# A change to a kernel

A Trainium2 kernel in Tile. Each change is traced through the code before it is run; then its result is given, and at the end why.

## The inputs

From the reference program:

~~~python
D_MODEL = 2048
BATCH = 1
SEQ = 256
DEPTH = 1
CHUNK = 64
EPS = 1e-6
HALF_STEP = 0.5
D_FF = 5632
CONV_DIM = 1024
CONV_WIDTH = 31
RET_HEADS = 4
RET_QK_DIM = 256
RET_V_DIM = 512
RET_QK = RET_HEADS * RET_QK_DIM
RET_V = RET_HEADS * RET_V_DIM
ROPE_BASE = 10000.0
N_MOD_LAYER = 9
IN_COLS = 2 * CONV_DIM + 2 * RET_QK + 2 * RET_V + 2 * D_MODEL
kernel_name = "chunk_causal_conv_retention_hybrid"
_drawn_inputs = setup_inputs
def setup_inputs(seed: int = 0) -> dict:
    key = jax.random.key(seed)
    ks = iter(jax.random.split(key, 32))
    L, D = DEPTH, D_MODEL
    def w(shape, fan_in):
        return jax.random.normal(next(ks), shape, jnp.float32) * (fan_in ** -0.5)
    def gain(shape):
        return 1.0 + 0.05 * jax.random.normal(next(ks), shape, jnp.float32)
    def bias(shape):
        return 0.02 * jax.random.normal(next(ks), shape, jnp.float32)
    return {
        "x": jax.random.normal(next(ks), (BATCH, SEQ, D), jnp.float32),
        "c": jax.random.normal(next(ks), (BATCH, D), jnp.float32),
        "ada_w": w((L, D, N_MOD_LAYER * D), D),
        "ada_b": bias((L, N_MOD_LAYER * D)),
        "ffn1_norm": gain((L, D)),
        "ffn1_w1": w((L, D, D_FF), D),
        "ffn1_w3": w((L, D, D_FF), D),
        "ffn1_w2": w((L, D_FF, D), D_FF),
        "mix_norm": gain((L, D)),
        "w_in": w((L, D, IN_COLS), D),
        "conv_dw_w": w((L, CONV_WIDTH, CONV_DIM), CONV_WIDTH),
        "conv_dw_b": bias((L, CONV_DIM)),
        "conv_ln_g": gain((L, CONV_DIM)),
        "conv_ln_b": bias((L, CONV_DIM)),
        "conv_pw_w": w((L, CONV_DIM, D), CONV_DIM),
        "ret_gn_g": gain((L, RET_V)),
        "ret_gn_b": bias((L, RET_V)),
        "ret_w_o": w((L, RET_V, D), RET_V),
        "w_out": w((L, D, D), D),
        "ffn2_norm": gain((L, D)),
        "ffn2_w1": w((L, D, D_FF), D),
        "ffn2_w3": w((L, D, D_FF), D),
        "ffn2_w2": w((L, D_FF, D), D_FF),
        "final_norm": gain((D,)),
        "ada_f_w": w((D, 2 * D), D),
        "ada_f_b": bias((2 * D,)),
    }
def setup_inputs(seed=0):
    import zlib
    import numpy as np
    out = dict(_drawn_inputs(seed))
    spreads = {}
    factors = {'ffn1_norm': 2.854,
     'conv_dw_b': 8.0,
     'conv_ln_g': 5.811,
     'conv_ln_b': 34.281,
     'ret_gn_g': 4.753,
     'ret_gn_b': 30.437,
     'ffn2_norm': 3.407}
    for name, (base, spread) in spreads.items():
        noise = np.random.default_rng([zlib.crc32(name.encode()), seed]).standard_normal(out[name].shape)
        drawn = base * np.exp(spread * noise) if base else spread * noise
        out[name] = jnp.asarray(drawn.astype(out[name].dtype))
    for name, factor in factors.items():
        out[name] = (out[name] * factor).astype(out[name].dtype)
    return out
~~~

## The kernel

This version passes the check below. Parts that the changes do not touch are left out, as marked.

~~~python
from contextlib import ExitStack
import numpy as np
import concourse.bass as bass
import concourse.tile as tile
from concourse import mybir
from concourse._compat import with_exitstack
F32 = mybir.dt.float32
F32R = mybir.dt.float32r
BF16 = mybir.dt.bfloat16
AF = mybir.ActivationFunctionType
ALU = mybir.AluOpType
P = 128
T = 256
D = 2048
ND = D // P
CONV = 1024
NC = CONV // P
TAPS = 31
PAD = TAPS - 1
H = 4
QK = 256
VD = 512
CHUNK = 64
EPS = 1e-6
S0 = 6
SETS = 4
KCUTS = [[0, 1, 6, 11, 16], [0, 2, 6, 11, 16], [0, 3, 6, 11, 16], [0, 3, 6, 11, 16]]
PACE = 0.9, 0.5
RUN_UP = 6, 5, 8, 20
GROUPS = [28, 16]
WARM = 4, 12
RAW, HI, LO = 4, 5, 5
ADA_FFN1, ADA_GATES, ADA_OUT, ADA_FFN2 = 0.7, 0.35, 0.65, 0.35
TAPS_HEADS, TAPS_GATES = 3.8, 3.2
V_N1, V_NM, V_N2, V_NF = 0, 16, 32, 48
V_AB = 64
V_FB = V_AB + 9 * ND
V_DW = V_FB + 2 * ND
V_DB = V_DW + NC * TAPS
V_LG = V_DB + NC
V_LB = V_LG + NC
V_GG = V_LB + NC
V_GB = V_GG + ND
V_ALL = V_GB + ND
@with_exitstack
def hybrid_layer(ctx, tc, xT, c, vecs, rope, decay, adaT, w13, w13s, w13t, mixs, w2g, w_ab, w_qk, w_v, w_g,
                 w_gc, w_gr, w_pw, w_o, w_out, out):
    nc = tc.nc
    V = nc.vector
    A = nc.scalar
    PE = nc.tensor
    keep = ctx.enter_context(tc.tile_pool(name="keep", bufs=1))
    wp = ctx.enter_context(tc.tile_pool(name="wp", bufs=1))
    dram = ctx.enter_context(tc.tile_pool(name="dram", bufs=1, space=bass.MemoryType.DRAM))
    psum = ctx.enter_context(tc.tile_pool(name="psum", bufs=4, space=bass.MemoryType.PSUM))
    def sb(pool, shape, name, dt=F32, tag=None, bufs=None):
        return pool.tile(shape, dt, name=name, tag=tag or name, bufs=bufs)
    def bank(name="ps"):
        return psum.tile([P, 512], F32, name=name, tag="mm", bufs=8)
    crow = sb(keep, [1, D], "crow", tag="h")
    nc.sync.dma_start(crow, c)
    vec = sb(keep, [P, V_ALL], "vec")
    x = sb(keep, [P, ND, T], "x1", tag="x")
    x_away = dram.tile([P, ND, T], F32, name="x_away")
    pin = tc.keep_in_program_order
    def raw_load(src, n):
        r = wp.tile([P, 2048], F32, name="raw", tag="raw", bufs=RAW)
        nc.sync.dma_start(r[:, :n], src)
        return r
    def ada_load(j, t):
        return raw_load(adaT[(j * ND + t) * P:(j * ND + t + 1) * P, :], D)
    first = [ada_load(1, 0)]
    pin(nc.sync.dma_start(vec, vecs))
    for t in range(0, ND, 4):
        pin(nc.sync.dma_start(x[:, t:t + 4], xT[:, t:t + 4]))
    first.append(ada_load(0, 0))
    ones = sb(keep, [P, P], "ones")
    V.memset(ones, 1.0)
    spare = sb(keep, [P, T], "spare", BF16)
    V.memset(spare, 1.0)
    def run_up(n):
        ps = bank("run_up")
        for i in range(n):
            pin(PE.matmul(ps[:, 0:T], spare[:, 0:P], spare, start=True, stop=True, skip_group_check=True))
    cb = sb(keep, [P, D], "cb")
    def cb_part(u):
        ps = bank("cb_ps")
        pin(PE.matmul(ps, ones[0:1, :], crow[:, u * 512:(u + 1) * 512], start=True, stop=True))
        pin(A.activation(cb[:, u * 512:(u + 1) * 512], ps, AF.Silu))
    mod = sb(keep, [P, 11, ND], "mod")
    half_g = sb(keep, [P, 2, ND], "half_g")
    scale = sb(keep, [P, 4, ND], "scale")
    def apart(pool, name, n):
        if name not in set_apart:
            set_apart.add(name)
            nc.gpsimd.memset(pool.tile([P, n // 4], F32, name=name, tag=name, bufs=1), 0.0)
    set_apart = set()
    def ada_reduce(j, t, r):
        b = V_AB + j * ND + t
        tc.keep_in_program_order(V.tensor_tensor_reduce(r, r, cb, 1.0, vec[:, b:b + 1], op0=ALU.mult, op1=ALU.add,
                                                        accum_out=mod[:, j, t:t + 1]))
        if j in (2, 8):
            V.tensor_scalar(half_g[:, j // 8, t:t + 1], mod[:, j, t:t + 1], 0.5, None, op0=ALU.mult)
        elif j in SCALES:
            n, vn = SCALES[j]
            set_scale(n, j, vn, t, t + 1)
    def set_scale(n, j, vn, lo=0, hi=ND):
        V.scalar_tensor_tensor(out=scale[:, n, lo:hi], in0=mod[:, j, lo:hi], scalar=1.0,
                               in1=vec[:, vn + lo:vn + hi], op0=ALU.add, op1=ALU.mult)
    SCALES = {1: (0, V_N1), 4: (1, V_NM), 7: (2, V_N2), 10: (3, V_NF)}
    ada_todo = [(j, t) for j in (2, 4, 3, 5, 7, 6, 8, 10, 9) for t in range(ND)]
    credit = [0.0]
    ada_there = []
    def ada_ahead():
        if ada_todo:
            j, t = ada_todo.pop(0)
            ada_there.append((j, t, ada_load(j, t)))
    def ada_done():
        while ada_there:
            ada_reduce(*ada_there.pop(0))
    def ada_until(j, t=ND - 1):
        while (j, t) in ada_todo:
            ada_done()
            ada_ahead()
        if (j, t) in [e[:2] for e in ada_there]:
            ada_done()
# ... lines 127 to 129 left out
    later = []
    def after(n, fn):
        later.append([n, fn])
    def tick():
        ada_done()
        credit[0] += rate["ada"]
        if credit[0] >= 1.0:
            credit[0] -= 1.0
            ada_ahead()
        taps_credit[0] += rate["taps"]
        while taps_credit[0] >= 1.0:
            taps_credit[0] -= 1.0
            if taps:
                taps.pop(0)()
        due = []
        for e in later:
            e[0] -= 1
            if e[0] <= 0:
                due.append(e)
        for e in due:
            later.remove(e)
            e[1]()
    def flush_later():
        while later:
            later.sort(key=lambda e: e[0])
            later.pop(0)[1]()
    def prep(src, nk, w, ticks=True, pinned=False):
        n = nk * w
        r = raw_load(src, n)
        hk = (nk + 1) // 2
        got = []
        for k0 in range(0, nk, hk):
            k1 = min(nk, k0 + hk)
            c0, c1 = k0 * w, k1 * w
            apart(wp, "apart_w", 64)
            hi = wp.tile([P, 1024], F32R, name="hi", tag="hi", bufs=HI)
            i = A.copy(hi[:, :c1 - c0], r[:, c0:c1])
            if pinned:
                pin(i)
            lo = wp.tile([P, 1024], F32R, name="lo", tag="lo", bufs=LO)
            apart(wp, "apart_s", 192)
            V.tensor_tensor(lo[:, :c1 - c0], r[:, c0:c1], hi[:, :c1 - c0].bitcast(F32), op=ALU.subtract)
            for k in range(k0, k1):
                b = slice((k - k0) * w, (k - k0 + 1) * w)
                got.append((hi[:, b], lo[:, b], hi))
        if ticks:
            tick()
        return got
    def mm3(o, st, mv, start, stop, skip=False):
        PE.matmul(o, st[0], mv[0], start=start, stop=False, skip_group_check=skip)
        PE.matmul(o, st[0], mv[1], start=False, stop=False, skip_group_check=skip)
        PE.matmul(o, st[1], mv[0], start=False, stop=stop, skip_group_check=skip)
    def by_halves(o, st, mv, stop=False, skip=False):
        for c in (0, P):
            PE.matmul(o[:, c:c + P], st, mv[:, c:c + P], start=False, stop=stop, skip_group_check=skip)
    def gemm(o, w, mv, k0=0, k2=None, anew=False):
        n = len(w)
        if k2 is None:
            k2 = n
        while k0 < k2:
# ... lines 190 to 201 left out
            k0 = k1
    def pair(ws, mv, anew=False):
        ps = bank()
        for u in range(2):
            gemm(ps[:, u * T:(u + 1) * T], ws[u](), mv, anew=anew and u == 0)
        return ps
    def two(ps):
        return ps.rearrange("p (u t) -> p u t", u=2)
    eps = sb(keep, [P, 1], "eps")
    V.memset(eps, EPS)
    idle = sb(keep, [P, 1], "idle")
    ssq = sb(keep, [P, 2, T], "ssq")
    def table(f, seen):
        return A.activation(idle, seen, f, bias=eps[:, 0:1], scale=0.0)
    def warm(n, mv):
        ps = bank("warm")
        for i in range(n):
            PE.matmul(ps[:, 0:P], ones, mv[:, 0:P], start=True, stop=True, skip_group_check=True)
    def rstd_from(sums, n, name, pin=lambda i: i):
        y = sb(keep, [P, T], name + "_y", tag="rs_y")
        w = sb(keep, [P, T], name + "_w", tag="rs_w")
        r = sb(keep, [P, T], name + "_r", tag="rs_r")
        pin(A.activation(y, sums, AF.Abs_reciprocal_sqrt, bias=eps[:, 0:1], scale=1.0 / n))
        pin(V.tensor_scalar(w, sums, -0.5 / n, -0.5 * EPS, op0=ALU.mult, op1=ALU.add))
        pin(V.tensor_tensor(w, w, y, op=ALU.mult))
        pin(V.tensor_tensor(w, w, y, op=ALU.mult))
        pin(V.scalar_tensor_tensor(out=r, in0=w, scalar=1.5, in1=y, op0=ALU.add, op1=ALU.mult))
        return r
    def partition_sums(parts, name):
        ps = bank(name)[:, 0:T]
        for i, p in enumerate(parts):
            PE.matmul(ps, ones, p, start=i == 0, stop=i == len(parts) - 1)
        return ps
    def new_h():
        return sb(keep, [P, ND, 2, T], "h", F32R)
    def bc(r, n):
        return r.unsqueeze(1).to_broadcast([P, n, T])
    def squares(pool, t, tag="sq", bufs=1):
        if t == 0:
            A.activation(ssq, x[:, 0:2], AF.Square)
        else:
            sq = sb(pool, [P, 2, T], "sq", tag=tag, bufs=bufs)
            A.activation(sq, x[:, t:t + 2], AF.Square)
            V.tensor_tensor(ssq, ssq, sq, op=ALU.add)
    class Stream:
        def __init__(self, pool, gate, tags=("sq", "sq1")):
            self.pool, self.gate, self.tags = pool, gate, tags
        def into_x(self, t, ps):
            V.scalar_tensor_tensor(out=x[:, t], in0=ps, scalar=self.gate[:, t:t + 1], in1=x[:, t],
                                   op0=ALU.mult, op1=ALU.add)
        def add(self, t, ps, last=True, store=False):
            for u in range(2):
                self.into_x(t + u, ps[:, u * T:(u + 1) * T])
            if last:
                squares(self.pool, t, self.tags[0])
            if store:
                nc.scalar.dma_start(x_away[:, t:t + 2], x[:, t:t + 2])
        def finish(self, ws, mv, name, store=False, more=True):
            t = ND - 2
            sq = [sb(self.pool, [P, T], "sq1", tag=self.tags[1], bufs=2) for _ in range(2)]
            ps = bank()[:, 0:T]
            gemm(ps, ws[0](), mv)
            V.tensor_tensor(ssq[:, 0], ssq[:, 0], ssq[:, 1], op=ALU.add)
            self.into_x(t, ps)
            A.activation(sq[0], x[:, t], AF.Square)
            V.tensor_tensor(sq[0], sq[0], ssq[:, 0], op=ALU.add)
            ps, sums = bank()[:, 0:T], bank(name)[:, 0:T]
            w = ws[1]()
            gemm(ps, w, mv, 0, len(w) // 2)
            PE.matmul(sums, ones, sq[0], start=True, stop=False)
            gemm(ps, w, mv, len(w) // 2)
            self.into_x(t + 1, ps)
            V.tensor_tensor(sq[1], x[:, t + 1], x[:, t + 1], op=ALU.mult)
            if more:
                warm(WARM[0], ones)
            PE.matmul(sums, ones, sq[1], start=False, stop=True)
            if more:
                warm(WARM[1], sq[1])
            if store:
                nc.scalar.dma_start(x_away[:, t:t + 2], x[:, t:t + 2])
            return rstd_from(sums, D, name)
    def modulated(pool, dst, t, r, n, j, between=None, spare="s"):
        a = sb(pool, [P, T], "xr", tag="g", bufs=2)
        V.tensor_tensor(a, x[:, t], r, op=ALU.mult)
        if between:
            between()
        if t < 2:
            A.activation(dst[:, t, 0], a, AF.Identity, bias=mod[:, j, t:t + 1], scale=scale[:, n, t:t + 1])
            f = sb(pool, [P, T], "hf", tag=spare, bufs=4 if spare == "s" else 1)
            V.tensor_scalar(f, a, scale[:, n, t:t + 1], mod[:, j, t:t + 1], op0=ALU.mult, op1=ALU.add)
            V.tensor_tensor(dst[:, t, 1], f, dst[:, t, 0].bitcast(F32), op=ALU.subtract)
            return
        A.activation(a, a, AF.Identity, bias=mod[:, j, t:t + 1], scale=scale[:, n, t:t + 1])
        A.copy(dst[:, t, 0], a)
        V.tensor_tensor(dst[:, t, 1], a, dst[:, t, 0].bitcast(F32), op=ALU.subtract)
    def normed(pool, r, n, j, spare="s"):
        dst = new_h()
        for t in range(ND):
            modulated(pool, dst, t, r, n, j, spare=spare)
        return [dst[:, t] for t in range(ND)]
    def across_first(w, h, banks):
        for b0 in range(0, 2 * S0, S0):
            for half in range(3):
                for b in range(b0, b0 + S0):
                    pin(PE.matmul(banks[b // 2][:, b % 2 * T:(b % 2 + 1) * T], w[b][half // 2], h[:, half % 2],
                                  start=b % 2 == 0 and half == 0, stop=False, skip_group_check=True))
    def across(w, h, banks, start, stop, anew=False):
        for b in range(2 * S0):
            o = banks[b // 2][:, b % 2 * T:(b % 2 + 1) * T]
            if anew and b == 0:
                PE.matmul(o, w[b][0], h[:, 0], start=start, stop=False, skip_group_check=True)
                by_halves(o, w[b][0], h[:, 1], skip=True)
                by_halves(o, w[b][1], h[:, 0], stop, True)
                continue
            mm3(o, w[b], (h[:, 0], h[:, 1]), start and b % 2 == 0, stop, skip=True)
    def prep_first(src, between):
        n = S0 * P
        r = raw_load(src, 2 * n)
        his, los = [], []
        for u in range(2):
            apart(wp, "apart_w", 64)
            his.append(wp.tile([P, 1024], F32R, name="hi", tag="hi", bufs=HI))
            pin(A.copy(his[u][:, :n], r[:, u * n:(u + 1) * n]))
            los.append(wp.tile([P, 1024], F32R, name="lo", tag="lo", bufs=LO))
            apart(wp, "apart_s", 192)
        between()
        for u in range(2):
            pin(V.tensor_tensor(los[u][:, :n], r[:, u * n:(u + 1) * n], his[u][:, :n].bitcast(F32), op=ALU.subtract))
        return [(his[u][:, b * P:(b + 1) * P], los[u][:, b * P:(b + 1) * P], his[u]) for u in range(2) for b in range(S0)]
    def side_by_side(srcs, h, ks, banks, ticks=True):
        for i, k in enumerate(ks):
            w = prep(srcs[k], 2 * S0, P, ticks)
            across(w, h[k], banks, i == 0, i == len(ks) - 1, i == 1)
    def hidden(pool, s):
        a = sb(pool, [P, T], "a", tag="s", bufs=4)
        A.activation(a, s[:, 0], AF.Silu)
        V.tensor_tensor(a, a, s[:, 1], op=ALU.mult)
        hl = sb(pool, [P, 2, T], "s2", F32R, tag="s2", bufs=GROUPS[0] + 1)
        A.copy(hl[:, 0], a)
        V.tensor_tensor(hl[:, 1], a, hl[:, 0].bitcast(F32), op=ALU.subtract)
        return hl
    def ffn(pool, i, h, s, store, name):
        f0 = 0
        for g, n in enumerate(GROUPS):
            last = g == len(GROUPS) - 1
            begun = f0 + len(s)
            for f in range(begun, f0 + n):
                ps = pair([lambda u=u: prep(w13[i, u, f], ND, P) for u in range(2)], h, f == begun)
                s.append(hidden(pool, two(ps)))
            st = Stream(pool, half_g[:, i])
            cuts = [0, n] if n <= ND else [0, n // 2, n]
            for t in range(0, ND, 2):
                if last and t == ND - 4:
                    table(AF.Abs_reciprocal_sqrt, x[:, t - 1, 0:1])
                    ada_until(9 if i else 3)
                    ada_done()
                    rate["ada"] = 0.0
                ada_until(8 if i else 2, t + 1)
                if last:
                    ada_until(10 if i else 4, t + 1)
                ws = [lambda u=u: [e for a, b in zip(cuts, cuts[1:])
                                   for e in prep(w2g[i][g][t + u, :, a * P:b * P], b - a, P)]
                      for u in range(2)]
                if last and t == ND - 2:
                    return st.finish(ws, s, name, store, i == 0)
                st.add(t, pair(ws, s, t == 0), last, last and store)
            f0 += n
            s = []
    with tc.tile_pool(name="ffn1", bufs=1) as pool:
        hh = new_h()
        sq = [sb(pool, [P, 2, T], "sq", tag="s2", bufs=GROUPS[0] + 1) for _ in range(0, ND, 2)]
        ps = bank("r0")[:, 0:T]
        def square(i, e):
            a = x[:, 2 * i:2 * i + 2]
            pin(A.activation(sq[i], a, AF.Square) if e is A else e.tensor_tensor(sq[i], a, a, op=ALU.mult))
        def join(i, j):
            pin(V.tensor_tensor(sq[i], sq[i], sq[j], op=ALU.add))
        def total(i):
            for u in range(2):
                pin(PE.matmul(ps, ones, sq[i][:, u], start=i == 0 and u == 0, stop=i == 6 and u == 1,
                              skip_group_check=True))
        run_up(RUN_UP[0])
        cb_part(0)
        cb_part(1)
        square(0, A)
        square(1, V)
        join(0, 1)
        cb_part(2)
        square(2, A)
        square(3, V)
        join(2, 3)
        join(0, 2)
        cb_part(3)
        run_up(RUN_UP[1])
        total(0)
        run_up(RUN_UP[2])
        for i in range(4, 8):
            square(i, A)
        pin(table(AF.Abs_reciprocal_sqrt, sq[7][:, 0, 0:1]))
        ada_reduce(1, 0, first[0])
        join(4, 5)
        total(4)
        join(6, 7)
        total(6)
        run_up(RUN_UP[3])
        ada_reduce(0, 0, first[1])
        r = rstd_from(ps, D, "r0", pin)
        h = [hh[:, t] for t in range(ND)]
        def unlock(half):
            t = half // 2
            if t == 0:
                if half:
                    modulated(pool, hh, t, r, 0, 0)
            elif half % 2 == 0:
                ada_reduce(1, t, ada_load(1, t))
            else:
                ada_reduce(0, t, ada_load(0, t))
                modulated(pool, hh, t, r, 0, 0)
        parts = [None] * (SETS * S0)
        s = [None] * (SETS * S0)
        locked = list(range(2 * ND))
        due = 0.0
        units = []
        for g in range(len(KCUTS[0]) - 1):
            units += [(st, k) for st in (range(SETS) if g % 2 == 0 else reversed(range(SETS)))
                      for k in range(KCUTS[st][g], KCUTS[st][g + 1])]
        visits = 0
        ahead = []
        for i, (st, k) in enumerate(units):
            while i and locked and (locked[0] <= 2 * k + 1 or due >= 1.0):
                due = max(0.0, due - 1.0)
                unlock(locked.pop(0))
            due += PACE[0] if i < 11 else PACE[1]
            begins = i == 0 or units[i - 1][0] != st
            ends = i == len(units) - 1 or units[i + 1][0] != st
            if begins:
                banks = [bank() for _ in range(S0)]
            visits += begins
            if i:
                across(ahead.pop() if ahead else prep(w13s[st, k], 2 * S0, P, False), h[k], banks, begins, ends,
                       begins and visits % 2 == 0)
            else:
                w = prep_first(w13s[0, 0], lambda: [unlock(locked.pop(0)) for _ in range(2)])
                ahead.append(prep(w13s[units[1]], 2 * S0, P, False, True))
                across_first(w, h[0], banks)
            for b in range(S0 if ends else 0):
                f = st * S0 + b
                o = two(banks[b])
                if parts[f] is None:
                    parts[f] = sb(pool, [P, 2, T], "part", tag="s2", bufs=GROUPS[0] + 1)
                    A.copy(parts[f], o)
                else:
                    V.tensor_tensor(parts[f], o, parts[f], op=ALU.add)
                if k == ND - 1:
                    s[f] = hidden(pool, parts[f])
        r = ffn(pool, 0, h, s, True, "r1")
        h = normed(pool, r, 1, 3)
    with tc.tile_pool(name="mix", bufs=1) as pool:
        y = sb(pool, [P, NC, PAD + T + 2], "y")
        V.memset(y[:, :, 0:PAD], 0.0)
        acc = sb(pool, [P, NC, T], "acc")
        og = sb(keep, [P, ND, T], "og", tag="x")
        def t512(name):
            return sb(pool, [P, 2, T], name, tag="t512", bufs=3)
        def glu(t, ps):
            g = sb(pool, [P, T], "g", bufs=2)
            A.activation(g, ps[:, T:], AF.Sigmoid)
            V.tensor_tensor(y[:, t, PAD:PAD + T], ps[:, 0:T], g, op=ALU.mult)
            dw = V_DW + t * TAPS
            def tap(k):
                if k == 0:
                    V.tensor_scalar(acc[:, t], y[:, t, 0:T], vec[:, dw:dw + 1], vec[:, V_DB + t:V_DB + t + 1],
                                    op0=ALU.mult, op1=ALU.add)
                else:
                    tc.keep_in_program_order(V.scalar_tensor_tensor(
                        out=acc[:, t], in0=y[:, t, k:k + T], scalar=vec[:, dw + k:dw + k + 1],
                        in1=acc[:, t], op0=ALU.mult, op1=ALU.add))
            taps.extend([lambda k=k: tap(k) for k in range(TAPS)])
        def normal(dst, n, name, done):
            a = sb(pool, [P, 2, T], name + "_a", tag="cs_a", bufs=1)
            V.tensor_tensor(a, dst[:, 0:2], dst[:, 2:4], op=ALU.add)
            for t in range(4, n, 2):
                V.tensor_tensor(a, a, dst[:, t:t + 2], op=ALU.add)
            def centre():
                m = sb(pool, [P, T], name + "_mean", tag="mean", bufs=1)
                A.activation(m, partition_sums([a[:, 0], a[:, 1]], name + "_m"), AF.Copy, scale=1.0 / (n * P))
                for t in range(0, n, 4):
                    V.tensor_tensor(dst[:, t:t + 4], dst[:, t:t + 4], bc(m, 4), op=ALU.subtract)
                b = sb(pool, [P, 2, T], name + "_b", tag="cs_a", bufs=1)
                A.activation(b, dst[:, 0:2], AF.Square)
                for t in range(2, n, 2):
                    q = sb(pool, [P, 2, T], name + "_q", tag="cs_q", bufs=1)
                    A.activation(q, dst[:, t:t + 2], AF.Square)
                    V.tensor_tensor(b, b, q, op=ALU.add)
                after(2, lambda: finish(b))
            def finish(b):
                r = rstd_from(partition_sums([b[:, 0], b[:, 1]], name + "_v"), n * P, name)
                for t in range(0, n, 4):
                    V.tensor_tensor(dst[:, t:t + 4], dst[:, t:t + 4], bc(r, 4), op=ALU.mult)
                done()
            after(2, centre)
        def gate(src, t):
            return pair([lambda u=u: prep(src[t + u], ND, P) for u in range(2)], h, t == 8)
        z = []
        def conv_out():
            rate["ada"] = ADA_OUT
            zs = [sb(pool, [P, NC // 2, 2, T], f"z{i}", F32R, tag="y" if i == 0 else "z1") for i in range(2)]
            for t in range(NC):
                zt = zs[t // 4][:, t % 4]
                A.activation(acc[:, t], acc[:, t], AF.Identity, bias=vec[:, V_LB + t:V_LB + t + 1],
                             scale=vec[:, V_LG + t:V_LG + t + 1])
                g = sb(pool, [P, T], "g", bufs=2)
                A.activation(g, acc[:, t], AF.Sigmoid)
                V.tensor_tensor(acc[:, t], acc[:, t], g, op=ALU.mult)
                A.copy(zt[:, 0], acc[:, t])
                V.tensor_tensor(zt[:, 1], acc[:, t], zt[:, 0].bitcast(F32), op=ALU.subtract)
                z.append(zt)
        with tc.tile_pool(name="mix1", bufs=1) as p1:
            cs = sb(p1, [P, 2, T], "cs")
            nc.sync.dma_start(cs, rope)
            def halves(src, name):
                hi = sb(p1, [P, 2, T], name + "_hi", F32R)
                lo = sb(p1, [P, 2, T], name + "_lo", F32R)
                A.copy(hi, src)
                V.tensor_tensor(lo, src, hi.bitcast(F32), op=ALU.subtract)
                return hi, lo
            def rotary(ps, name):
                a, b, f = t512("rot_a"), t512("rot_b"), t512("rot_f")
                V.tensor_tensor(a, two(ps), bc(cs[:, 0], 2), op=ALU.mult)
                V.tensor_tensor(b, two(ps), bc(cs[:, 1], 2), op=ALU.mult)
                V.tensor_tensor(f[:, 0], a[:, 0], b[:, 1], op=ALU.subtract)
                V.tensor_tensor(f[:, 1], b[:, 0], a[:, 1], op=ALU.add)
                return halves(f, name)
            def q_and_k(hd):
                got = []
                for which in range(2):
                    ps = pair([lambda u=u: prep(w_qk[which, hd, u], ND, P) for u in range(2)], h)
                    got.append(rotary(ps, "qk"[which]))
                return got
            def value(hd):
                banks = bank(), bank()
                for q in range(4):
                    w = prep(w_v[hd, q], 4, VD)
                    for k in range(4):
                        kt = q * 4 + k
                        for tb, b in enumerate(banks):
                            ts = slice(tb * P, (tb + 1) * P)
                            mm3(b, (h[kt][:, 0, ts], h[kt][:, 1, ts]), w[k], kt == 0, kt == ND - 1)
                hi = sb(p1, [P, 2, VD], "v_hi", F32R)
                lo = sb(p1, [P, 2, VD], "v_lo", F32R)
                for tb, b in enumerate(banks):
                    A.copy(hi[:, tb], b)
                    V.tensor_tensor(lo[:, tb], b, hi[:, tb].bitcast(F32), op=ALU.subtract)
                return hi, lo
            def scores(hd, qk):
                (q_hi, q_lo), (k_hi, k_lo) = qk
                dm = sb(p1, [P, 2, T], "dm", bufs=2)
                nc.sync.dma_start(dm, decay[hd])
                ps = bank()
                for m in range(2):
                    ms = slice(m * P, (m + 1) * P)
                    for d in range(2):
                        mm3(ps[:, m * T:(m + 1) * T], (k_hi[:, d, ms], k_lo[:, d, ms]),
                            (q_hi[:, d], q_lo[:, d]), d == 0, d == 1)
                apart(p1, "apart_p", 192)
                sc = t512("sc")
                V.tensor_tensor(sc, two(ps), dm, op=ALU.mult)
                return halves(sc, "p")
            def outputs(hd, v, p):
                oh = og[:, hd * 4:(hd + 1) * 4]
                for e in range(0, 4, 2):
                    ps = bank()
                    for u in range(2):
                        es = slice((e + u) * P, (e + u + 1) * P)
                        for m in range(2):
                            mm3(ps[:, u * T:(u + 1) * T], (v[0][:, m, es], v[1][:, m, es]),
                                (p[0][:, m], p[1][:, m]), m == 0, m == 1)
                    A.copy(oh[:, e:e + 2], two(ps))
                def gain():
                    for e in range(4):
                        t = hd * 4 + e
                        A.activation(oh[:, e], oh[:, e], AF.Identity, bias=vec[:, V_GB + t:V_GB + t + 1],
                                     scale=vec[:, V_GG + t:V_GG + t + 1])
                normal(oh, 4, f"gn{hd}", gain)
            rate["ada"] = 0.0
            banks = [bank() for _ in range(S0)]
            side_by_side(mixs, h, range(ND), banks)
            rate["taps"] = TAPS_HEADS
            qk = [rotary(banks[0], "q")]
            apart(p1, "apart_k", 64)
            qk.append(rotary(banks[1], "k"))
            for t in range(S0 - 2):
                glu(t, banks[2 + t])
            v = value(0)
            for hd in range(H):
                p = scores(hd, qk)
                if hd == 0:
                    for t in range(S0 - 2, NC):
                        glu(t, pair([lambda u=u: prep(w_ab[u, t], ND, P) for u in range(2)], h))
                if hd < H - 1:
                    qk = q_and_k(hd + 1)
                else:
                    ps_g = gate(w_g, 0)
                outputs(hd, v, p)
                if hd < H - 1:
                    v = value(hd + 1)
        with tc.tile_pool(name="mix2", bufs=1) as p2:
            r2 = sb(p2, [P, ND, 2, T], "r2", F32R)
            rate["ada"] = ADA_GATES
            rate["taps"] = TAPS_GATES
            def halved(dst, t, src):
                A.copy(dst[:, t:t + 2, 0], src)
                V.tensor_tensor(dst[:, t:t + 2, 1], src, dst[:, t:t + 2, 0].bitcast(F32), op=ALU.subtract)
# ... lines 615 to 671 left out
    with tc.tile_pool(name="ffn2", bufs=1) as pool:
        rate["ada"] = ADA_FFN2
        banks = [bank() for _ in range(S0)]
# ... lines 675 to 687 left out
def _blocks(w):
    k, n = w.shape
    return np.ascontiguousarray(
        w.reshape(k // P, P, n // P, P).transpose(2, 1, 0, 3).reshape(n // P, P, k))
def _cols(v):
    return np.asarray(v).reshape(-1, P).T
def _rope():
    inv = 10000.0 ** (-np.arange(0, QK, 2, dtype=np.float32) / np.float32(QK))
    ang = np.arange(T, dtype=np.float32)[None, :] * inv.astype(np.float32)[:, None]
    return np.stack([np.cos(ang), np.sin(ang)], axis=1).astype(np.float32)
def _decay():
    i = np.arange(T)
    far = np.abs(i[:, None] - i[None, :]).astype(np.float64)
    seen = (i[:, None] // CHUNK) <= (i[None, :] // CHUNK)
    out = []
    for hd in range(H):
        g = np.log(1.0 - 2.0 ** (-5.0 - hd))
        m = np.where(seen, np.exp(far * g), 0.0) * QK ** -0.5
        out.append(m.reshape(2, P, T).transpose(1, 0, 2))
    return np.ascontiguousarray(np.stack(out).astype(np.float32))
def kernel(**inputs):
# ... lines 709 to 725 left out
    first = w13[0, :, :SETS * S0].reshape(2, SETS, S0, P, ND, P)
    arrays["w13s"] = con(first.transpose(1, 4, 3, 2, 0, 5).reshape(SETS, ND, P, 2 * S0 * P))
    first = w13[1, :, :S0].reshape(2, S0, P, ND, P)
# ... lines 729 to 742 left out
    first = np.concatenate([w_in[cut[1]:cut[1] + 2], w_in[cut[2]:cut[2] + 2],
                            w_in[:2 * NC].reshape(2, NC, P, D)[:, :n].transpose(1, 0, 2, 3).reshape(2 * n, P, D)])
# ... lines 745 to 753 left out
    ap = {n: nc.dram_tensor(f"in_{n}", v.shape, mybir.dt.from_np(v.dtype), kind="ExternalInput").ap()
          for n, v in arrays.items()}
    out = nc.dram_tensor("out_0", (P, ND, T), F32, kind="ExternalOutput").ap()
# ... lines 757 to 763 left out
~~~

## The check

Each version is built for the chip and then run in the instruction-level simulator with its race detector on. The run must end, and the outputs must be finite and agree with the reference within bounds. A version can fail by a data race, a semaphore race, a deadlock, NaN or inf, wrong values, a read of memory that it has not written, or a refusal by the build. The simulator fills memory that was never written with NaN and refuses most reads of bytes that still belong to an earlier tile. Tile gives a tile its slot at its first write; tiles of one tag take their slots in the order in which the code first writes them, while other ready work may be reordered; a deadlock over slots is found when the kernel is built. The race detector takes semaphore waits and drains, with what follows from them, as order. Queue order serves between TensorE's matmuls and transposes, except in the row-tile case below; on another engine it does not order a compute instruction's write after an earlier compute instruction's read, whatever the distance. It also counts as data races, when nothing orders them, two engines on one PSUM bank and 32-partition quadrant, reads included; two matmuls from different row tiles of one tiling mode into one bank and quadrant; and two Pool instructions in which different Q7 cores both read or both write the same 16 partitions, the cores being counted from each operand's start partition. A wait on an engine's compute instruction covers its earlier compute instructions. Most reads of SBUF or PSUM bytes last written under another tensor's name are refused, padding included.

## Change 1, to the kernel above

~~~diff
--- before.py
+++ after.py
@@ -24,13 +24,14 @@
 EPS = 1e-6
 S0 = 6
 SETS = 4
-KCUTS = [[0, 1, 6, 11, 16], [0, 2, 6, 11, 16], [0, 3, 6, 11, 16], [0, 3, 6, 11, 16]]
-PACE = 0.9, 0.5
-RUN_UP = 6, 5, 8, 20
+VISITS = [(0, 0, 1), (1, 0, 1), (2, 0, 2), (3, 0, 3), (0, 1, 4), (1, 1, 5), (2, 2, 6), (3, 3, 8), (0, 4, 9), (1, 5, 11),
+          (2, 6, 12), (3, 8, 16), (0, 9, 16), (1, 11, 16), (2, 12, 16)]
+PACE = 0.65
+RUN_UP = 15, 3, 24
 GROUPS = [28, 16]
 WARM = 4, 12
 RAW, HI, LO = 4, 5, 5
-ADA_FFN1, ADA_GATES, ADA_OUT, ADA_FFN2 = 0.7, 0.35, 0.65, 0.35
+ADA_FFN1, ADA_GATES, ADA_OUT, ADA_FFN2 = 0.55, 0.45, 0.65, 0.35
 TAPS_HEADS, TAPS_GATES = 3.8, 3.2
 V_N1, V_NM, V_N2, V_NF = 0, 16, 32, 48
 V_AB = 64
@@ -57,35 +58,41 @@
         return pool.tile(shape, dt, name=name, tag=tag or name, bufs=bufs)
     def bank(name="ps"):
         return psum.tile([P, 512], F32, name=name, tag="mm", bufs=8)
-    crow = sb(keep, [1, D], "crow", tag="h")
-    nc.sync.dma_start(crow, c)
+    pin = tc.keep_in_program_order
+    ones = sb(keep, [P, P], "ones")
+    spare = sb(keep, [P, T], "spare", BF16)
+    V.memset(spare, 1.0)
+    cpad = sb(keep, [P, D], "cpad", tag="h")
+    V.memset(cpad, 0.0)
+    pin(nc.sync.dma_start(cpad[0:1, :], c))
+    V.memset(ones, 1.0)
     vec = sb(keep, [P, V_ALL], "vec")
     x = sb(keep, [P, ND, T], "x1", tag="x")
     x_away = dram.tile([P, ND, T], F32, name="x_away")
-    pin = tc.keep_in_program_order
-    def raw_load(src, n):
+    def raw_load(src, n, pieces=1):
         r = wp.tile([P, 2048], F32, name="raw", tag="raw", bufs=RAW)
-        nc.sync.dma_start(r[:, :n], src)
+        for u in range(pieces):
+            k = slice(u * n // pieces, (u + 1) * n // pieces)
+            nc.sync.dma_start(r[:, k], src[:, k])
         return r
-    def ada_load(j, t):
-        return raw_load(adaT[(j * ND + t) * P:(j * ND + t + 1) * P, :], D)
+    def ada_load(j, t, pieces=1):
+        return raw_load(adaT[(j * ND + t) * P:(j * ND + t + 1) * P, :], D, pieces)
+    def x_load(t0, t1):
+        for t in range(t0, t1, 4):
+            pin(nc.sync.dma_start(x[:, t:t + 4], xT[:, t:t + 4]))
+    x_load(0, ND // 2)
+    pin(nc.sync.dma_start(vec[:, :V_DW], vecs[:, :V_DW]))
     first = [ada_load(1, 0)]
-    pin(nc.sync.dma_start(vec, vecs))
-    for t in range(0, ND, 4):
-        pin(nc.sync.dma_start(x[:, t:t + 4], xT[:, t:t + 4]))
-    first.append(ada_load(0, 0))
-    ones = sb(keep, [P, P], "ones")
-    V.memset(ones, 1.0)
-    spare = sb(keep, [P, T], "spare", BF16)
-    V.memset(spare, 1.0)
+    x_load(ND // 2, ND)
+    first.append(ada_load(0, 0, 2))
+    up = bank("run_up")
     def run_up(n):
-        ps = bank("run_up")
         for i in range(n):
-            pin(PE.matmul(ps[:, 0:T], spare[:, 0:P], spare, start=True, stop=True, skip_group_check=True))
+            pin(PE.matmul(up[:, 0:T], spare[:, 0:P], spare, start=True, stop=True, skip_group_check=True))
     cb = sb(keep, [P, D], "cb")
     def cb_part(u):
         ps = bank("cb_ps")
-        pin(PE.matmul(ps, ones[0:1, :], crow[:, u * 512:(u + 1) * 512], start=True, stop=True))
+        pin(PE.matmul(ps, ones, cpad[:, u * 512:(u + 1) * 512], start=True, stop=True))
         pin(A.activation(cb[:, u * 512:(u + 1) * 512], ps, AF.Silu))
     mod = sb(keep, [P, 11, ND], "mod")
     half_g = sb(keep, [P, 2, ND], "half_g")
@@ -95,10 +102,15 @@
             set_apart.add(name)
             nc.gpsimd.memset(pool.tile([P, n // 4], F32, name=name, tag=name, bufs=1), 0.0)
     set_apart = set()
+    half_sum = mod[:, 10, ND - 1:]
+    def ada_piece(j, t, r, piece=0, pieces=1):
+        b = V_AB + j * ND + t
+        k = slice(piece * D // pieces, (piece + 1) * D // pieces)
+        pin(V.tensor_tensor_reduce(r[:, k], r[:, k], cb[:, k], 1.0, half_sum if piece else vec[:, b:b + 1],
+                                   op0=ALU.mult, op1=ALU.add,
+                                   accum_out=half_sum if piece < pieces - 1 else mod[:, j, t:t + 1]))
     def ada_reduce(j, t, r):
-        b = V_AB + j * ND + t
-        tc.keep_in_program_order(V.tensor_tensor_reduce(r, r, cb, 1.0, vec[:, b:b + 1], op0=ALU.mult, op1=ALU.add,
-                                                        accum_out=mod[:, j, t:t + 1]))
+        ada_piece(j, t, r)
         if j in (2, 8):
             V.tensor_scalar(half_g[:, j // 8, t:t + 1], mod[:, j, t:t + 1], 0.5, None, op0=ALU.mult)
         elif j in SCALES:
@@ -223,8 +235,8 @@
         r = sb(keep, [P, T], name + "_r", tag="rs_r")
         pin(A.activation(y, sums, AF.Abs_reciprocal_sqrt, bias=eps[:, 0:1], scale=1.0 / n))
         pin(V.tensor_scalar(w, sums, -0.5 / n, -0.5 * EPS, op0=ALU.mult, op1=ALU.add))
-        pin(V.tensor_tensor(w, w, y, op=ALU.mult))
-        pin(V.tensor_tensor(w, w, y, op=ALU.mult))
+        pin(A.activation(r, y, AF.Square))
+        pin(V.tensor_tensor(w, w, r, op=ALU.mult))
         pin(V.scalar_tensor_tensor(out=r, in0=w, scalar=1.5, in1=y, op0=ALU.add, op1=ALU.mult))
         return r
     def partition_sums(parts, name):
@@ -300,23 +312,22 @@
             modulated(pool, dst, t, r, n, j, spare=spare)
         return [dst[:, t] for t in range(ND)]
     def across_first(w, h, banks):
-        for b0 in range(0, 2 * S0, S0):
-            for half in range(3):
-                for b in range(b0, b0 + S0):
-                    pin(PE.matmul(banks[b // 2][:, b % 2 * T:(b % 2 + 1) * T], w[b][half // 2], h[:, half % 2],
-                                  start=b % 2 == 0 and half == 0, stop=False, skip_group_check=True))
+        for half in range(3):
+            for b in range(2 * S0):
+                pin(PE.matmul(banks[b // 2][:, b % 2 * T:(b % 2 + 1) * T], w[b][half // 2], h[:, half % 2],
+                              start=b % 2 == 0 and half == 0, stop=False, skip_group_check=True))
     def across(w, h, banks, start, stop, anew=False):
         for b in range(2 * S0):
             o = banks[b // 2][:, b % 2 * T:(b % 2 + 1) * T]
             if anew and b == 0:
-                PE.matmul(o, w[b][0], h[:, 0], start=start, stop=False, skip_group_check=True)
-                by_halves(o, w[b][0], h[:, 1], skip=True)
-                by_halves(o, w[b][1], h[:, 0], stop, True)
+                for half in range(2):
+                    by_halves(o, w[b][0], h[:, half], skip=True)
+                PE.matmul(o, w[b][1], h[:, 0], start=False, stop=stop, skip_group_check=True)
                 continue
-            mm3(o, w[b], (h[:, 0], h[:, 1]), start and b % 2 == 0, stop, skip=True)
+            mm3(o, w[b], (h[:, 0], h[:, 1]), start and (stop or b % 2 == 0), stop, skip=True)
     def prep_first(src, between):
         n = S0 * P
-        r = raw_load(src, 2 * n)
+        r = raw_load(src, 2 * n, 2)
         his, los = [], []
         for u in range(2):
             apart(wp, "apart_w", 64)
@@ -370,7 +381,7 @@
     with tc.tile_pool(name="ffn1", bufs=1) as pool:
         hh = new_h()
         sq = [sb(pool, [P, 2, T], "sq", tag="s2", bufs=GROUPS[0] + 1) for _ in range(0, ND, 2)]
-        ps = bank("r0")[:, 0:T]
+        sums = bank("r0")[:, 0:T]
         def square(i, e):
             a = x[:, 2 * i:2 * i + 2]
             pin(A.activation(sq[i], a, AF.Square) if e is A else e.tensor_tensor(sq[i], a, a, op=ALU.mult))
@@ -378,34 +389,31 @@
             pin(V.tensor_tensor(sq[i], sq[i], sq[j], op=ALU.add))
         def total(i):
             for u in range(2):
-                pin(PE.matmul(ps, ones, sq[i][:, u], start=i == 0 and u == 0, stop=i == 6 and u == 1,
+                pin(PE.matmul(sums, ones, sq[i][:, u], start=i == 0 and u == 0, stop=i == 7 and u == 1,
                               skip_group_check=True))
         run_up(RUN_UP[0])
         cb_part(0)
-        cb_part(1)
         square(0, A)
         square(1, V)
+        cb_part(1)
         join(0, 1)
         cb_part(2)
         square(2, A)
         square(3, V)
+        cb_part(3)
         join(2, 3)
         join(0, 2)
-        cb_part(3)
-        run_up(RUN_UP[1])
+        pin(table(AF.Abs_reciprocal_sqrt, cb[:, D - 1:D]))
         total(0)
+        ada_reduce(1, 0, first[0])
+        for i in range(4, 8):
+            run_up(RUN_UP[1])
+            square(i, A)
+            total(i)
+        for u in range(2):
+            ada_piece(0, 0, first[1], u, 2)
+        r = rstd_from(sums, D, "r0", pin)
         run_up(RUN_UP[2])
-        for i in range(4, 8):
-            square(i, A)
-        pin(table(AF.Abs_reciprocal_sqrt, sq[7][:, 0, 0:1]))
-        ada_reduce(1, 0, first[0])
-        join(4, 5)
-        total(4)
-        join(6, 7)
-        total(6)
-        run_up(RUN_UP[3])
-        ada_reduce(0, 0, first[1])
-        r = rstd_from(ps, D, "r0", pin)
         h = [hh[:, t] for t in range(ND)]
         def unlock(half):
             t = half // 2
@@ -421,29 +429,30 @@
         s = [None] * (SETS * S0)
         locked = list(range(2 * ND))
         due = 0.0
-        units = []
-        for g in range(len(KCUTS[0]) - 1):
-            units += [(st, k) for st in (range(SETS) if g % 2 == 0 else reversed(range(SETS)))
-                      for k in range(KCUTS[st][g], KCUTS[st][g + 1])]
+        units = [(st, k) for st, k0, k1 in VISITS for k in range(k0, k1)]
         visits = 0
-        ahead = []
+        second = False
         for i, (st, k) in enumerate(units):
+            due += PACE
             while i and locked and (locked[0] <= 2 * k + 1 or due >= 1.0):
                 due = max(0.0, due - 1.0)
                 unlock(locked.pop(0))
-            due += PACE[0] if i < 11 else PACE[1]
             begins = i == 0 or units[i - 1][0] != st
             ends = i == len(units) - 1 or units[i + 1][0] != st
             if begins:
                 banks = [bank() for _ in range(S0)]
             visits += begins
-            if i:
-                across(ahead.pop() if ahead else prep(w13s[st, k], 2 * S0, P, False), h[k], banks, begins, ends,
-                       begins and visits % 2 == 0)
+            if not i:
+                w = prep_first(w13s[0, 0], lambda: [unlock(locked.pop(0)) for _ in range(2)])
+                nc.sync.dma_start(vec[:, V_DW:], vecs[:, V_DW:])
+                ahead = prep(w13s[units[1]], 2 * S0, P, False, True)
+                across_first(w, h[0], banks)
             else:
-                w = prep_first(w13s[0, 0], lambda: [unlock(locked.pop(0)) for _ in range(2)])
-                ahead.append(prep(w13s[units[1]], 2 * S0, P, False, True))
-                across_first(w, h[0], banks)
+                w, ahead = ahead or prep(w13s[st, k], 2 * S0, P, False), None
+                across(w, h[k], banks, begins, ends, second and visits % 2 == 0)
+            second = begins
+            if not locked:
+                tick()
             for b in range(S0 if ends else 0):
                 f = st * S0 + b
                 o = two(banks[b])
@@ -477,29 +486,38 @@
                         out=acc[:, t], in0=y[:, t, k:k + T], scalar=vec[:, dw + k:dw + k + 1],
                         in1=acc[:, t], op0=ALU.mult, op1=ALU.add))
             taps.extend([lambda k=k: tap(k) for k in range(TAPS)])
-        def normal(dst, n, name, done):
-            a = sb(pool, [P, 2, T], name + "_a", tag="cs_a", bufs=1)
-            V.tensor_tensor(a, dst[:, 0:2], dst[:, 2:4], op=ALU.add)
-            for t in range(4, n, 2):
-                V.tensor_tensor(a, a, dst[:, t:t + 2], op=ALU.add)
-            def centre():
+        def joined(b):
+            V.tensor_tensor(b[:, 0], b[:, 0], b[:, 1], op=ALU.add)
+            return [b[:, 0]]
+        def normal(dst, n, name, done, centred=False):
+            def mean():
+                a = sb(pool, [P, 2, T], name + "_a", tag="cs_a", bufs=1)
+                V.tensor_tensor(a, dst[:, 0:2], dst[:, 2:4], op=ALU.add)
+                for t in range(4, n, 2):
+                    V.tensor_tensor(a, a, dst[:, t:t + 2], op=ALU.add)
+                a = joined(a)
+                after(2, lambda: centre(a))
+            def centre(a):
                 m = sb(pool, [P, T], name + "_mean", tag="mean", bufs=1)
-                A.activation(m, partition_sums([a[:, 0], a[:, 1]], name + "_m"), AF.Copy, scale=1.0 / (n * P))
+                A.activation(m, partition_sums(a, name + "_m"), AF.Copy, scale=1.0 / (n * P))
                 for t in range(0, n, 4):
                     V.tensor_tensor(dst[:, t:t + 4], dst[:, t:t + 4], bc(m, 4), op=ALU.subtract)
+                variance()
+            def variance():
                 b = sb(pool, [P, 2, T], name + "_b", tag="cs_a", bufs=1)
                 A.activation(b, dst[:, 0:2], AF.Square)
                 for t in range(2, n, 2):
                     q = sb(pool, [P, 2, T], name + "_q", tag="cs_q", bufs=1)
                     A.activation(q, dst[:, t:t + 2], AF.Square)
                     V.tensor_tensor(b, b, q, op=ALU.add)
+                b = joined(b)
                 after(2, lambda: finish(b))
             def finish(b):
-                r = rstd_from(partition_sums([b[:, 0], b[:, 1]], name + "_v"), n * P, name)
+                r = rstd_from(partition_sums(b, name + "_v"), n * P, name)
                 for t in range(0, n, 4):
                     V.tensor_tensor(dst[:, t:t + 4], dst[:, t:t + 4], bc(r, 4), op=ALU.mult)
                 done()
-            after(2, centre)
+            (variance if centred else mean)()
         def gate(src, t):
             return pair([lambda u=u: prep(src[t + u], ND, P) for u in range(2)], h, t == 8)
         z = []
@@ -549,9 +567,13 @@
                             mm3(b, (h[kt][:, 0, ts], h[kt][:, 1, ts]), w[k], kt == 0, kt == ND - 1)
                 hi = sb(p1, [P, 2, VD], "v_hi", F32R)
                 lo = sb(p1, [P, 2, VD], "v_lo", F32R)
+                m = sb(p1, [P, 2, 2], "v_mean", bufs=2)
                 for tb, b in enumerate(banks):
-                    A.copy(hi[:, tb], b)
-                    V.tensor_tensor(lo[:, tb], b, hi[:, tb].bitcast(F32), op=ALU.subtract)
+                    A.activation(t512("v_all"), two(b), AF.Copy, accum_out=m[:, 0, tb:tb + 1])
+                    A.activation(m[:, 1, tb:tb + 1], m[:, 0, tb:tb + 1], AF.Copy, scale=-1.0 / VD)
+                    A.activation(hi[:, tb], b, AF.Identity, bias=m[:, 1, tb:tb + 1])
+                    V.scalar_tensor_tensor(out=lo[:, tb], in0=b, scalar=m[:, 1, tb:tb + 1],
+                                           in1=hi[:, tb].bitcast(F32), op0=ALU.add, op1=ALU.subtract)
                 return hi, lo
             def scores(hd, qk):
                 (q_hi, q_lo), (k_hi, k_lo) = qk
@@ -563,7 +585,7 @@
                     for d in range(2):
                         mm3(ps[:, m * T:(m + 1) * T], (k_hi[:, d, ms], k_lo[:, d, ms]),
                             (q_hi[:, d], q_lo[:, d]), d == 0, d == 1)
-                apart(p1, "apart_p", 192)
+                apart(p1, "apart_p", 128)
                 sc = t512("sc")
                 V.tensor_tensor(sc, two(ps), dm, op=ALU.mult)
                 return halves(sc, "p")
@@ -582,7 +604,7 @@
                         t = hd * 4 + e
                         A.activation(oh[:, e], oh[:, e], AF.Identity, bias=vec[:, V_GB + t:V_GB + t + 1],
                                      scale=vec[:, V_GG + t:V_GG + t + 1])
-                normal(oh, 4, f"gn{hd}", gain)
+                normal(oh, 4, f"gn{hd}", gain, centred=True)
             rate["ada"] = 0.0
             banks = [bank() for _ in range(S0)]
             side_by_side(mixs, h, range(ND), banks)
~~~

### Trace

1. The hunks, in order.
- Constants: `VISITS` replaces `KCUTS`; `PACE`, `RUN_UP` and the ADA rates change.
- Start: `crow` [1, D] becomes `cpad` [P, D], tag "h"; `vec` loads in two parts; `raw_load` gains `pieces`; one `up` bank serves every `run_up`.
- `ada_piece`: a half-row reduction through `half_sum = mod[:, 10, ND - 1:]`.
- `rstd_from`: `r` first holds y squared.
- `across_first` runs half-outer; `across` has a new `anew` branch and start rule; `prep_first` loads in two pieces.
- ffn1 start: `sums` is fed by `total(0)` and `total(4..7)`.
- Unit loop: `VISITS`, the flag `second`, a `tick()`.
- `normal` gains `joined` and `centred`; `value` subtracts a mean held in `v_mean`; `apart_p` shrinks.

2. `cpad`. `V.memset(cpad, 0.0)` writes all [128, 2048], then the DMA writes row 0. `PE.matmul(ps, ones, cpad[...])` contracts 128 rows, 127 of them zero, which gives c on every partition. Every byte is written under the name `cpad` before the read. `hh`, the next tile of tag "h", is first written in the first `modulated`, after `cb_part(3)`. Tile derives the memset-to-DMA dependency from the overlap. Sound.

3. `vec`. Are columns past `V_DW` read before their load? Norm gains (0 to 63), `V_AB` and `V_FB` all lie below `V_DW`. The taps, `V_DB`, `V_LG` and `V_GG` are first used in mix, after `nc.sync.dma_start(vec[:, V_DW:], vecs[:, V_DW:])` is written at i = 0. Closed.

4. `half_sum` is mod[:, 10, 15:16], shape [P, 1]. Piece 0 covers columns 0:1024, starts from `vec[:, b:b+1]` and writes `half_sum`; piece 1 covers 1024:2048, starts from `half_sum` and writes mod[:, 0, 0]. The genuine (10, 15) entry is reduced later from `ada_todo` and overwrites it. The Trainium skill's page on the Vector engine warns that a [P, 1] result used as the next op's scalar is stale without a semaphore; Tile tracks this read-after-write on `mod` and emits the wait. The value is right.

5. `rstd_from`. r = y²; w = (-0.5 s/n - 0.5 eps)·y²; r = (w + 1.5)·y. This is the same Newton step with one product order changed. The last line overwrites r and reads only w and y.

6. Sums. `join(0,1)`, `join(2,3)`, `join(0,2)` put squares 0 to 3 in sq[0]. `total(0)` starts with u = 0; totals 4 to 7 accumulate, with stop at i = 7. All eight are counted once. `run_up` matmuls between them write `up`, another bank, so their start clears no bits of `sums`.

7. `across_first` at i = 0, unit (0, 0). Half 0 goes over b = 0..11: even b starts and clears its bank; odd b lacks start, finds clear bits in columns 256:512 and overwrites. Halves 1 and 2 accumulate. This agrees with the accumulate rule of the Trainium skill's page on PSUM.

8. The unit loop by hand. `units` opens (0,0), (1,0), (2,0), (2,1), (3,0), (3,1), (3,2), ...
- i = 0: begins, ends, visits = 1. At the end `second = begins` sets True.
- i = 1, unit (1,0): `units[0][0]` is 0, so begins is True; `units[2]` is (2,0), so ends is True. Six new banks are taken; visits = 2. The call is `across(w, h[0], banks, True, True, second and visits % 2 == 0)`, and `second` still holds the True of i = 0. Hence `anew` is True on a unit that also begins its banks.
- i = 2, (2,0): `second` True, visits = 3, so anew is False. i = 3, (2,1): visits 3, False.
- i = 5, (3,1): `second` True, visits = 4, begins False: the intended use, with banks already started at (3,0).
- Last visit, (2, 12, 16): visits = 15, odd, so never anew.

9. What does the anew branch do with start = True? For b = 0:
`by_halves(o, w[b][0], h[:, half], skip=True)` for both halves, then
`PE.matmul(o, w[b][1], h[:, 0], start=False, stop=stop, ...)`.
`by_halves` passes `start=False` always. The removed line had `start=start`. So no matmul into banks[0][:, 0:256] at i = 1 carries start.

10. Could another matmul clear the bank first? b = 0 comes first in `across`. b = 1 goes through `mm3` with `start and (stop or b % 2 == 0)`, which is True because stop is True. That clears the bits of the bank only after b = 0 has accumulated, and leaves b = 0's data. So b = 1 is right and b = 0 is not repaired. Banks 1 to 5 have start on both their groups, each whole before the next, and are right.

11. What was in the bank? Twelve "mm" tiles precede this one: `up`, four `cb_ps`, `r0` and six of visit 1, over 8 slots. In rotation the thirteenth takes the slot of the fourth `cb_ps`, whose matmul set the bits on all 512 columns and left c[1536:2048] there. Slot choice is not printed, but each earlier kind writes at least columns 0:256 and nothing clears those bits without writing them: `up` leaves 128, `r0` the sums of squares, the visit-1 banks leave partial products. By the PSUM rule a matmul without start adds where the bit is set, so the stale, finite values are added to the new product.

12. Does the sum reach the output? At i = 1, ends is True: f = 1·6 + 0 = 6, `parts[6]` is None, `A.copy(parts[6], o)` takes the wrong left half. Later visits add to `parts[6]`, and `hidden` applies Silu. One 128-feature block of 44 has an error of the order of c (about 1) or larger in its gate input, for every token. The rest of the kernel splits operands into hi and lo to keep fp32-like precision, so such an error should not fit the bounds. `skip_group_check=True` keeps the group check off these matmuls.

13. Could it show as a refused read instead? The accumulate takes in another tile's bytes, but inside a matmul, and the explicit readers (`A.copy`) see bytes last written under the new tile's name. The simulator follows the written-bits, so an accumulation is the likelier treatment; a refusal remains possible. NaN is not expected here, since the bank was written before with finite values.

14. Remaining places. `value`: per-token mean over 512 columns, negated by scale -1/VD, added to b in hi and in lo; centring v centres the outputs over the head, so `centred=True` is sound. `two(b)` and `t512` are both [128, 2, 256]. `v_all` has no reader and frees its slot. `joined` adds the halves before one ones-matmul; b of tag "cs_a" is first written after `a` was read in `centre`. The loop's `tick()` reduces each pending raw tile one tick after its load, with RAW = 4. Parts of `gemm`, of the mix2 and ffn2 stages and of `kernel` are left out; nothing is claimed of them.

15. Weighing. The missing start at i = 1 follows from printed lines and occurs on every schedule. No earlier race or build refusal was found. The run is forecast to end with finite but wrong outputs, with a refusal over stale bytes as the second possibility.

Verdict before the run: it gives wrong values (chance of passing: 6 in 100).

### Result

The version read memory that it had not written, or went out of bounds.

~~~text
RuntimeError: Attempt to read data for psum tensor ps_295 (id: 13) accessed memory that's potentially conflicting with
  - r0_107 (line 60, id: 2)
~~~

## Trying a fix

Steps 8 to 11 found it. ps_295, id 13, is the thirteenth bank created, banks[0] of unit (1, 0); its startless accumulate meets bytes of r0_107, id 2. Line 60 is bank's allocation. `second` must exclude one-unit visits; mending it there keeps the `anew` split for started banks.

~~~diff
--- before.py
+++ after.py
@@ -451,5 +451,5 @@
                 w, ahead = ahead or prep(w13s[st, k], 2 * S0, P, False), None
                 across(w, h[k], banks, begins, ends, second and visits % 2 == 0)
-            second = begins
+            second = begins and not ends
             if not locked:
                 tick()
~~~

Unit (1, 0) now goes through `mm3`, whose first matmul has start, so nothing accumulates onto old bytes. `anew` stays on second units of even visits, such as (3, 1), whose banks are started. No tile or slot is added. The remaining risk is a later fault never reached: the new ticks, the mean in `value`, or left-out callers. The printed lines show none, so a pass is likely. Chance of passing: 85 in 100.

The patched version passed the check.

The run confirms that, with unit (1, 0) sent through `mm3`, the version ends with outputs within bounds and that no later fault stood behind this one; the patched version was not run on a chip. The patch cures the fault and adds no order. Only i = 1 takes another path, so the split at (3, 1) stays. That the accumulate made the refused read is likely; the message names no instruction.

## Why change 1 failed

The check refuses most reads of bytes that still belong to an earlier tile, and an accumulate onto set written-bits reads its destination. Before the change the branch was reached at `begins`, but its first matmul carried `start=start`, so it overwrote.

A chip would be harmed too: the Trainium skill's PSUM page says that a matmul without the first-matmul flag adds where the written-bit is set.

The trace in hindsight. Steps 8 to 10 reached the cause. Step 13 went wrong: "The simulator follows the written-bits, so an accumulation is the likelier treatment". It took an accumulate inside a matmul to be unlikely to count as a read of the earlier tile, though it left a refusal possible. Step 11 itself had set down that the matmul adds to old data. The set bits are what makes the add a read, so the two simulator rules agree, and the refusal comes before any wrong value reaches `parts[6]`.

Step 11 also guessed by rotation that the slot was that of the fourth `cb_ps`, while the message names r0. The step had marked slot choice as not printed and covered `r0` among the alternatives, so the finding stood. Step 12's wrong output describes what a chip would give, not how the check fails. Step 15's forecast of a run that ends, and the verdict of wrong values, fall with step 13; the refusal that step 15 put second is what happened.

To carry over. When the condition for a branch of matmuls without start is moved from a visit's first unit to its second, run the flag through one-unit visits. Count an accumulate onto set written-bits, in bytes that the new tile has not yet written, as a read of the slot's earlier tile, which this simulator refuses.
